# A change to a kernel

A Trainium2 kernel in raw Bass. Each change is traced through the code before it is run; then its result is given, and at the end why.

## The inputs

From the reference program:

~~~python
D_MODEL = 1024
BATCH = 1
SEQ = 1024
DEPTH = 1
GRID_W = 64
CTX_LEN = 256
MIX_DIM = D_MODEL
ATT_DIM = MIX_DIM // 2
CONV_DIM = MIX_DIM - ATT_DIM
HEAD_DIM = 64
N_HEADS = ATT_DIM // HEAD_DIM
NA_ROWS = 8
NA_COLS = 16
CONV_WIDTH = 31
D_FF = 4 * D_MODEL
IN_PROJ_DIM = 3 * ATT_DIM + 2 * CONV_DIM
N_MOD = 6
ROPE_BASE = 10000.0
EPS = 1e-6
MEM_LEN = 256
N_HEADS_MLA = 8
QK_NOPE_DIM = 64
QK_ROPE_DIM = 32
QK_HEAD_DIM = QK_NOPE_DIM + QK_ROPE_DIM
V_HEAD_DIM = 64
Q_LORA_RANK = 3 * D_MODEL // 8
KV_LORA_RANK = D_MODEL // 4
MLA_WIDTH = N_HEADS_MLA * V_HEAD_DIM
CONV_WIDTH_2 = D_MODEL // 2
CONV_K = 3
N_HEADS_MEM = 4
MEM_HEAD_DIM = 128
MEM_WIDTH = N_HEADS_MEM * MEM_HEAD_DIM
N_BRANCH = 3
Q_BLOCK = 128
IN_SIZES = (Q_LORA_RANK, KV_LORA_RANK, QK_ROPE_DIM,
            CONV_WIDTH_2, CONV_WIDTH_2, CONV_WIDTH_2,
            MEM_WIDTH,
            MLA_WIDTH, CONV_WIDTH_2, MEM_WIDTH,
            N_BRANCH * D_MODEL)
IN_WIDTH = sum(IN_SIZES)
def setup_inputs(seed=0):
    out = dict(first_inputs(seed))
    for name, value in second_inputs(seed + 1).items():
        if name != "x":
            out[name + "_2"] = value
    return out
def setup_inputs(seed=0):
    import zlib
    import numpy as np
    out = dict(_drawn_inputs(seed))
    spreads = {}
    factors = {'ctx': 2.682,
     'norm1_g': 8.0,
     'norm2_g': 5.147,
     'dw_bias': 8.0,
     'conv_ln_g': 8.0,
     'conv_ln_b': 8.0,
     'rpb': 6.693,
     'b_gate_2': 4.6,
     'q_norm_g_2': 8.0,
     'kv_norm_g_2': 7.921,
     'q_head_g_2': 8.0,
     'k_head_g_2': 8.0,
     'mem_norm_g_2': 8.0,
     'mem_q_g_2': 8.0,
     'mem_k_g_2': 8.0,
     'conv_b_2': 6.959}
    for name, (base, spread) in spreads.items():
        noise = np.random.default_rng([zlib.crc32(name.encode()), seed]).standard_normal(out[name].shape)
        drawn = base * np.exp(spread * noise) if base else spread * noise
        out[name] = __import__('jax').numpy.asarray(drawn.astype(out[name].dtype))
    for name, factor in factors.items():
        out[name] = (out[name] * factor).astype(out[name].dtype)
    return out
~~~

## The kernel

This version passes the check below. Parts that the changes do not touch are left out, as marked.

~~~python
import collections
import itertools
from contextlib import ExitStack
import numpy as np
import concourse.bass as bass
from concourse import mybir
F32 = mybir.dt.float32
F32R = mybir.dt.float32r
I32 = mybir.dt.int32
ALU = mybir.AluOpType
ACT = mybir.ActivationFunctionType
AX = mybir.AxisListType.X
P = 128
T = 1024
# ... lines 15 to 18 left out
CTX = 256
# ... lines 20 to 22 left out
HEADS = 8
HD = 64
NA_R, NA_C = 8, 16
# ... lines 26 to 28 left out
K_ROWS, K_COLS = 12, 32
# ... lines 30 to 34 left out
NOPE = 64
# ... lines 36 to 71 left out
SHARED = {tag: (kind, stages[:i]) for kind, stages in KINDS.items() for i, (tag, _) in enumerate(stages)}
# ... lines 73 to 76 left out
def build(nc, x_t, ctx_t, mem_t, w_ada, w_ada_late, units, small, rope_c, rope_s, na_bias, positions, out, x_spill,
          rs_spill, v_spill):
    def sbuf_map():
        at = (nc.sbuf_base + 63) // 64 * 64
        return at, at + 43 * 1024 + 512
    base, arena = sbuf_map()
    def fixed(name, shape, offset, dt=F32):
        return nc.alloc_sbuf_tensor_at(name, [P, *shape], dt, offset=base + offset)
    def place(name, shape, kib, dt=F32):
        return nc.alloc_sbuf_tensor_at(name, [P, *shape], dt, offset=arena + int(kib * 1024))
    KIB = 1024
# ... lines 88 to 90 left out
    tmp = fixed("tmp", [4, T], 24 * KIB)
    ident = fixed("ident", [P], 40 * KIB)
    ones = fixed("ones", [P], 40 * KIB + 512)
# ... lines 94 to 96 left out
    def sp_(name, n=1, k=0):
        return par[:, SMALL[name] + k:SMALL[name] + k + n]
# ... lines 99 to 102 left out
    eps_col = der[:, 107:108]
# ... lines 104 to 156 left out
    k_h = place("k_h", [HEADS, T], 64)
# ... lines 158 to 164 left out
    k_turned = place("k_turned", [T], 92)
# ... lines 166 to 201 left out
    aux = nc.alloc_psum_tensor("aux", [P, T], F32)
# ... lines 203 to 205 left out
    def sem(name):
        tag, _, what = name.partition("_")
        if tag in SHARED:
            name = f"{SHARED[tag][0]}_{what}"
        if name not in sems:
            sems[name] = nc.alloc_semaphore(name)
        return sems[name]
    def reach(e, name, value):
        tag, _, what = name.partition("_")
        if tag in SHARED:
            kind, before = SHARED[tag]
            value = value + sum(COUNTS.get(f"{t}_{what}", n) for t, n in before)
        e.wait_ge(sem(name), value)
# ... lines 219 to 228 left out
        def add(self, name, n=1):
# ... lines 230 to 237 left out
        pe.matmul(dst, wh, xh, start=first, stop=False)
        pe.matmul(dst, wh, xl, start=False, stop=False)
        return pe.matmul(dst, wl, xh, start=False, stop=last)
# ... lines 241 to 303 left out
    QTR = T // 4
    assert QTR == CTX
    def packed_sums(pe, dst, src, rows=P):
# ... lines 307 to 314 left out
    def column_sums(pe, tag, src, nk, width, rows=P, ready=None):
        for k in range(nk):
            reach(pe, f"{tag}_sq", k + 1)
            for lo in range(0, width, HALF):
                n = min(HALF, width - lo)
                last = pe.matmul(aux[0:rows, lo:lo + n], ones[0:rows, 0:rows], src(k)[:, lo:lo + n],
# ... lines 321 to 334 left out
    def rms_act(e, ch, tag, src, nk, width, n, scale_from_ready=None, tmp=tmp, rs=3, root=True):
# ... lines 336 to 342 left out
        if root:
            root_act(e, tag, tmp[:, rs, 0:width], aux[:, 0:width], n, eps_col)
    def root_act(e, tag, dst, src, n, eps):
        e.activation(dst, src, ACT.Sqrt, scale=1.0 / n, bias=eps).then_inc(sem(f"{tag}_root"), 1)
    def inverse_dve(e, tag, k, root):
        reach(e, f"{tag}_root", k)
        e.reciprocal(root, root).then_inc(sem(f"{tag}_rs"), 1)
        reach(e, f"{tag}_rs", k)
    def rms_pe(e, tag, nk, width, tmp=tmp):
        column_sums(e, tag, lambda k: tmp[:, k % 2], nk, width)
    def rms_dve(e, ch, tag, width, tmp=tmp, rs=3):
        inverse_dve(e, tag, 1, tmp[:, rs, 0:width])
    def norm_act(e, ch, tag, nk, width, hi, scale, bias, func=ACT.Identity, tmp=tmp):
# ... lines 356 to 361 left out
    def norm_dve(e, ch, tag, nk, width, src, hi, lo, tmp=tmp, rs=None):
# ... lines 363 to 366 left out
        for k in range(nk):
            if k >= 2:
                reach(e, f"{tag}_lo", k - 1)
            e.tensor_tensor(tmp[:, k % 2, 0:width], src(k), (tmp[:, 3] if rs is None else rs)[:, 0:width], ALU.mult)\
# ... lines 371 to 404 left out
    def ada_mod_dve(e, ch, g):
# ... lines 406 to 408 left out
        bias = sp_("b_ada", 16).rearrange("p (s k) -> p s k", s=2)[:, :, 2 * g:2 * g + 2].unsqueeze(3).broadcast_to([P, 2, 2, 2])
        e.tensor_tensor(made, turned, bias, ALU.add).then_inc(sem("ada_mod"), 1)
        reach(e, "ada_mod", g + 1)
        gain = sp_("norm1", 2, 2 * g).unsqueeze(2).broadcast_to([P, 2, 2])
        ch(e.scalar_tensor_tensor(out=der[:, 64:80].rearrange("p (two k) -> p k two", two=2)[:, 2 * g:2 * g + 2],
                                  in0=two_streams(8 + 2 * g, 2), scalar=1.0, in1=gain, op0=ALU.add, op1=ALU.mult))
    def first_sums_pe(e):
        for k in range(KD):
            reach(e, "r1_sq", k + 1)
            for q in range(4):
                last = e.matmul(aux[32 * q:32 * q + 32, 0:QTR], ones[:, 0:32], tmp[:, k % 2, q * QTR:(q + 1) * QTR],
# ... lines 420 to 427 left out
    def first_norm_dve(e, ch):
# ... lines 429 to 431 left out
        inverse_dve(e, "r1", 1, tmp[:, 3, 0:QTR])
# ... lines 433 to 435 left out
        for k in range(KD):
            if k >= 2:
                reach(e, "n1_lo", k - 1)
            e.tensor_tensor(tmp[:, k % 2], x_sb[:, k], aux[:], ALU.mult).then_inc(sem("n1_nm"), 1)
# ... lines 440 to 445 left out
    def first_pair_pe(e, pos):
# ... lines 447 to 463 left out
        spread(e, aux[:], tmp[:, 3, 0:QTR]).then_inc(sem("r1_spread"), 1)
# ... lines 465 to 475 left out
    def first_act(e):
        root_act(e, "r1", tmp[:, 3, 0:QTR], aux[:, 0:QTR], D, eps_col)
# ... lines 478 to 486 left out
    def constants_dve(e, ch):
        ch(e.memset(eps_col, EPS))
# ... lines 489 to 492 left out
        ch(e.tensor_scalar(qh_s, sp_("qh"), QK ** -0.5, None, ALU.mult))
        ch(e.tensor_tensor(both_g, sp_("final", 8), sp_("norm_2", 8), ALU.mult))
        ch(e.tensor_scalar(mq_s, sp_("mq"), P ** -0.5, None, ALU.mult))
# ... lines 496 to 513 left out
    def late_end_dve(e, ch):
        reach(e, "late_tr", 1)
        turned = late_turned.rearrange("p (n two) -> p n two", two=2)
        ch(e.tensor_tensor(mod_x[:, 16:16 + N_LATE], turned[:, :, 0], sp_("b_ada", N_LATE, 16), ALU.add))
        ch(e.scalar_tensor_tensor(out=a2, in0=mod_x[:, 32:40], scalar=1.0, in1=sp_("norm2", 8), op0=ALU.add, op1=ALU.mult))
    SWAP = [(i + 16) % 32 for i in range(32)]
    def proj1_pe(e, pos):
# ... lines 521 to 531 left out
        def turn_v(j):
# ... lines 533 to 536 left out
            for t in range(TT):
                e.transpose(aux[:, t * P:(t + 1) * P], tmp[:, 2 + j % 2, t * P:(t + 1) * P], ident[:])
# ... lines 539 to 563 left out
    def proj1_act(e, pos, ch):
        def v_out_act(j):
            reach(e, "v_tr", j + 1)
            if j >= 2:
                reach(e, f"v_spill{j % 2}", 16)
            copy(e, v_out[:, j % 2], aux[:].rearrange("p (t c) -> p t c", c=P)).then_inc(sem("v_turned"), 1)
            reach(e, "v_turned", j + 1)
            e.dma_start(v_spill[j].rearrange("(t p) c -> p t c", p=P), v_out[:, j % 2]).then_inc(sem(f"v_spill{j % 2}"), 16)
# ... lines 572 to 666 left out
    class Attention:
        def __init__(self, tag, heads, nkeys, bufs, score, v_of, store, bias=None, extra=None, beside_pe=None, beside_dve=None,
# ... lines 669 to 671 left out
            self.tag, self.n, self.nkeys, self.nkt = tag, heads * TT, nkeys, nkeys // P
# ... lines 673 to 677 left out
        def pe(self, e, pos):
# ... lines 679 to 683 left out
            def turn(i):
# ... lines 685 to 689 left out
                for b in range(self.nkt):
                    last = e.transpose(aux[:, b * P:(b + 1) * P], self.prob[:, i % 2, b * P:(b + 1) * P], ident[:])
# ... lines 692 to 711 left out
        def act(self, e, pos, ch):
# ... lines 713 to 725 left out
            def move(i):
# ... lines 727 to 729 left out
                copy(e, self.prob_t[:, i % 2, 0:self.split], aux[:, 0:self.split * P].rearrange("p (b k) -> p b k", k=P))\
# ... lines 731 to 738 left out
        def dve(self, e, pos, ch):
# ... lines 740 to 757 left out
            def move(i):
                if self.nkt > self.split:
# ... lines 760 to 762 left out
                    e.tensor_copy(self.prob_t[:, i % 2, self.split:self.nkt],
                                  aux[:, self.split * P:self.nkt * P].rearrange("p (b k) -> p b k", k=P))\
# ... lines 765 to 785 left out
    NA_N = HEADS // 2 * TT
    def na_pe(e, pos):
        assert pos.use % 2 == 0
        def scores(i):
# ... lines 790 to 796 left out
            rows = [slice(0, 64), slice(64, 128)]
# ... lines 798 to 802 left out
            for s in range(2):
                e.matmul(region[:, s, 0:CTX], q_t[rows[s], j, q], k_ctx[rows[s], j], start=True, stop=True)
            for lo, n in ((0, 8), (8, 4)):
                for s in range(2):
                    at = CTX + lo * K_COLS
                    last = e.matmul(region[:, s, at:at + n * K_COLS].rearrange("p (r c) -> p r c", c=K_COLS),
                                    q_rot[j][rows[s], q], keys[rows[s], lo:lo + n], start=True, stop=True)
                    if lo:
                        last.then_inc(sem("na_scored"), 1)
        def turn(i):
            p = na_prob[:, i % 3]
            for s in range(2):
# ... lines 815 to 817 left out
                for b in range(4):
                    last = e.transpose(aux[:, s * HALF + b * P:s * HALF + (b + 1) * P], p[:, s, b * P:(b + 1) * P], ident[:])
# ... lines 820 to 858 left out
    def na_act(e, pos, ch):
# ... lines 860 to 864 left out
        def move(i, s):
# ... lines 866 to 868 left out
            copy(e, na_prob_t[:, i % 2, s, 0:4], aux[:, s * HALF:(s + 1) * HALF].rearrange("p (b k) -> p b k", k=P))\
# ... lines 870 to 954 left out
    def v_pair_load(e, j, cs):
        first = FIRST_COL[cs]
        for r in range(4):
            src = v_spill[j].rearrange("(g r c) f -> r c g f", r=4, c=W_GRID)[r, first:first + K_COLS]
# ... lines 959 to 968 left out
    def conv_tap(e, ch, n):
        j, k = divmod(n, TAPS)
        src, w = glu[:, j, k:k + T], sp_("dww", 1, j * TAPS + k)
        if k == 0:
            ch(e.tensor_scalar(conv[:, j], src, w, sp_("dwb", 1, j), ALU.mult, ALU.add))
# ... lines 974 to 984 left out
    def ln_mean_pe(e):
        reach(e, "conv_sum", 3)
        for lo in (0, HALF):
            last = e.matmul(region[:, 0, lo:lo + HALF], ones[:], conv_sum[:, lo:lo + HALF], start=True, stop=True)
        last.then_inc(sem("ln_sum"), 1)
    def ln_variance_pe(e):
        for j in range(4):
            reach(e, "ln_sq", j + 1)
            for q in range(4):
                last = e.matmul(aux[32 * q:32 * q + 32, 0:QTR], ones[:, 0:32], tmp_b[:, j, q * QTR:(q + 1) * QTR],
# ... lines 995 to 1007 left out
    def ln_dve(e, pos, ch):
        inverse_dve(e, "lnv", 1, ln_scale[:])
        reach(e, "ln_spread", 1)
        norm_dve(e, ch, "lnn", 4, T, lambda k: conv[:, k], mixc_hi, mixc_lo, tmp_b, pv_flat)
    def ln_act(e, pos, ch):
# ... lines 1013 to 1017 left out
        e.dma_start(pos_i[RR], positions.partition_broadcast(P - NOPE)).then_inc(sem("pos_ld"), 16)
        reach(e, "ln_sqmm", 1)
        root_act(e, "lnv", ln_scale[:], aux[:, 0:QTR], 512, eps_col)
        norm_act(e, ch, "lnn", 4, T, mixc_hi, lambda k: sp_("ln_g", 1, k), lambda k: sp_("ln_b", 1, k), ACT.Silu, tmp_b)
    class Joined:
        def __init__(self, a, b):
            self.parts = a, b
        def __getitem__(self, at):
            rows, k, cols = at
            return self.parts[k // 4][rows, k % 4, cols]
# ... lines 1028 to 1060 left out
    def r2_sums_pe(e, h):
        reach(e, "r2_acc", 6)
        reach(e, "r2_sq", 8 + h)
        for q in range(4):
            t = slice(h * HALF + q * P, h * HALF + (q + 1) * P)
            rows = slice(32 * q, 32 * q + 32)
            e.matmul(aux[rows, h * HALF:h * HALF + P], ones[:, 0:32], tmp[:, 2, t], start=True, stop=False)
            last = e.matmul(aux[rows, h * HALF:h * HALF + P], ones[:, 0:32], tmp[:, 1, t], start=False, stop=True)
# ... lines 1069 to 1075 left out
    def out1_dve(e, pos, ch):
# ... lines 1077 to 1107 left out
        def inverse(h):
            inverse_dve(e, "r2", h + 1, tmp[:, 3, h * P:(h + 1) * P])
# ... lines 1110 to 1131 left out
    table_spill = [v_spill[n, 0:HALF].rearrange("(p a) c -> p (a c)", p=P - NOPE) for n in (1, 2)]
    def sine_act(e, which):
        dst = (sine_at, angle[0])[which]
        reach(e, "angle", which + 1)
        e.activation(dst[RR], angle[2][RR], ACT.Sin).then_inc(sem("table"), 1)
        reach(e, "table", which + 1)
        e.dma_start(table_spill[which], dst[RR]).then_inc(sem("pos_ld"), 16)
    def out1_act(e, pos, ch):
# ... lines 1140 to 1156 left out
        def root(h):
            reach(e, "r2_sqmm", h + 1)
            root_act(e, "r2", tmp[:, 3, h * P:(h + 1) * P], aux[:, h * HALF:h * HALF + P], D, eps_col)
# ... lines 1160 to 1177 left out
    def angle_dve(e, ch, step):
        base, turns, rest = (x[RR] for x in angle)
        c1 = 6.28125
        c2 = float(np.float32(np.round((TWO_PI - c1) * 2 ** 21) / 2 ** 21))
        c3 = float(TWO_PI - c1 - c2)
        magic = 1.5 * 2 ** 23
        which, n = divmod(step - 2, 7)
        quarter, shift = [(0.0, 0.0), (0.25, np.pi / 2)][max(which, 0)]
        if step == 0:
            reach(e, "pos_ld", 16)
            ch(e.tensor_copy(base, pos_i[RR]))
        elif step == 1:
            ch(e.tensor_scalar(base, base, par[RR, SMALL["invf"]:SMALL["invf"] + 1], None, ALU.mult))
        elif n == 0:
            ch(e.tensor_scalar(turns, base, 1.0 / TWO_PI, quarter, ALU.mult, ALU.add))
        elif n == 1:
            ch(e.tensor_scalar(turns, turns, magic, magic, ALU.add, ALU.subtract))
        elif n == 2:
# ... lines 1196 to 1198 left out
        elif n == 3:
            ch(e.scalar_tensor_tensor(out=rest, in0=turns, scalar=-c2, in1=rest, op0=ALU.mult, op1=ALU.add))
        elif n == 4:
            ch(e.scalar_tensor_tensor(out=rest, in0=turns, scalar=-c3, in1=rest, op0=ALU.mult, op1=ALU.add))
        elif n == 5:
            ch(e.tensor_scalar(rest, rest, shift, 3.1415925, ALU.add, ALU.min))
        elif n == 6:
# ... lines 1206 to 1210 left out
    def mlp_pe(e, pos):
# ... lines 1212 to 1239 left out
        for g in range(1, MLP_GROUPS):
            for i in range(2):
                def set_free():
# ... lines 1243 to 1245 left out
                    elif i:
# ... lines 1247 to 1250 left out
    def tiles_pe(e, g):
        c, added, made = tile_chunk(g), 8 * (g - 2), FF_TILES + 8 * g
        near, far = slice(0, HALF), slice(HALF, T)
        def products(d, t, ks):
            at, s, cols = chunk_of(c + d)
            wh, wl = w_hi[at, s, cols], w_lo[at, s, cols]
# ... lines 1257 to 1285 left out
    def mlp_act(e, pos, ch, high):
# ... lines 1287 to 1349 left out
        for d in range(KD):
# ... lines 1351 to 1358 left out
            e.activation(nf_sum[:, 1 if d else 3], x1[:, d], ACT.Square, scale=sp_("final", 1, d)).then_inc(sem("nf_sq"), 1)
# ... lines 1360 to 1436 left out
    nf_a, nf_b = tmp[:, 3, 0:QTR], tmp[:, 3, QTR:2 * QTR]
    def nf_sums_pe(e):
        reach(e, "nf_acc", 14)
        packed_sums(e, aux[:, 0:QTR], nf_sum[:, 2]).then_inc(sem("nf_sqmm"), 1)
        packed_sums(e, aux[:, HALF:HALF + QTR], nf_sum[:, 3]).then_inc(sem("nf_sqmm"), 1)
# ... lines 1442 to 1477 left out
    def nf_dve(e, pos, ch):
        reach(e, "nf_sqmm", 2)
        e.tensor_scalar(nf_a, aux[:, 0:QTR], 1.0 / D, EPS, ALU.mult, ALU.add).then_inc(sem("nf_a"), 1)
        reach(e, "nf_a", 1)
        e.scalar_tensor_tensor(out=nf_b, in0=nf_a, scalar=EPS * D, in1=aux[:, HALF:HALF + QTR],
                               op0=ALU.mult, op1=ALU.add).then_inc(sem("nf_b"), 1)
        inverse_dve(e, "nf", 1, nf_b)
# ... lines 1485 to 1491 left out
    RR = slice(NOPE, P)
    LATS = NQL + NKVL
    lat_sums = {"rq": (range(NQL), aux[:, 0:QTR]), "rk": (range(NQL, LATS), aux[:, HALF:HALF + QTR])}
    lat_scale = place("lat_scale", [2, QTR], 94)
    def lat_pe(e, pos):
        def sums(tag):
            blocks, dst = lat_sums[tag]
            reach(e, "lat_sq", blocks[-1] + 1)
            for q in range(4):
                for i in blocks:
                    last = e.matmul(dst[32 * q:32 * q + 32], ones[:, 0:32], lat_sq[:, i, q * QTR:(q + 1) * QTR],
# ... lines 1503 to 1508 left out
        for i, (n, k) in enumerate(LAGGED):
# ... lines 1510 to 1524 left out
            elif n == 1:
# ... lines 1526 to 1538 left out
    def lat_act(e, pos, ch):
        def root(n, tag, blocks):
            reach(e, f"{tag}_mm", 1)
            root_act(e, tag, lat_scale[:, n], lat_sums[tag][1], P * blocks, eps_col)
# ... lines 1543 to 1555 left out
        norm_act(e, ch, "nq", NQL, T, ql_hi, lambda k: sp_("qn", 1, k), None)
# ... lines 1557 to 1559 left out
        copy(e, k_pe[RR], region[RR, use % 2]).then_inc(free[use % 2], 1)
        norm_act(e, ch, "nk", NKVL, T, kvl_hi, lambda k: sp_("kvn", 1, k), None)
    def lat_dve(e, pos, ch):
        r = RR
# ... lines 1564 to 1568 left out
        ch(e.memset(q_table[0:NOPE], 1.0))
        ch(e.tensor_copy(q_table[NOPE:QK], cos2[NOPE:QK]))
# ... lines 1571 to 1574 left out
        inverse_dve(e, "rq", 1, lat_scale[:, 0])
        reach(e, "rq_spread", 1)
        norm_dve(e, ch, "nq", NQL, T, lambda k: q_lat[:, k], ql_hi, ql_lo, rs=pv_flat)
        inverse_dve(e, "rk", 1, lat_scale[:, 1])
        reach(e, "rk_spread", 1)
        norm_dve(e, ch, "nk", NKVL, T, lambda k: kv_lat[:, k], kvl_hi, kvl_lo, rs=pv_flat)
    def k_turn_dve(e, ch, h):
        r, step = RR, h - 1
        if step == 0:
            ch(e.tensor_scalar(k_turned[r], k_pe[r], sp_("khr")[r], None, ALU.mult))
        elif step == 1:
            ch(e.stream_shuffle(tmp[r, 1], k_turned[r], SWAP))
        elif step == 2:
            ch(e.tensor_tensor(tmp[r, 1], tmp[r, 1], sin2[r], ALU.mult))
        elif step == 3:
            ch(e.tensor_tensor(k_turned[r], k_turned[r], cos2[r], ALU.mult))
        elif step == 4:
            ch(e.tensor_tensor(k_turned[r], k_turned[r], tmp[r, 1], ALU.add))
    class Head:
        def __init__(self, unit, off, last_of_unit, x, nk, m, rows, made, dst, finish, ready=None, before=None,
                     width=T):
            self.unit, self.off, self.last_of_unit, self.x, self.nk, self.m = unit, off, last_of_unit, x, nk, m
            self.rows, self.made, self.dst, self.finish, self.ready, self.before = rows, made, dst, finish, ready, before
            self.width = width
            self.packed = width == T
# ... lines 1600 to 1611 stand in the diff
            reach(e, f"wide_ld{h % 2}", 16 * (h // 2 + 1))
        def pe(self, e, pos, meanwhile=None):
            tag = self.tag
            def sums(h):
                reach(e, f"{tag}_sq", h + 1)
                if h >= 2:
                    reach(e, f"{tag}_root", h - 1)
                rows, bank, width = self.heads[h].rows, (h % 2) * HALF, self.heads[h].width
                src = tmp[0:rows, 2 + h % 2]
                if self.wide:
                    for a in range(2):
                        for q in range(4):
                            at = (2 * q + a) * P
                            last = e.matmul(aux[32 * q:32 * q + 32, bank:bank + P], half_ones[0:rows, a], src[:, at:at + P],
                                            start=(a == 0), stop=(a == 1))
                elif self.heads[h].packed:
                    last = packed_sums(e, aux[:, bank:bank + QTR], src, rows)
                else:
                    last = e.matmul(aux[:, bank:bank + width], ones[0:rows], src[:, 0:width], start=True, stop=True)
                last.then_inc(sem(f"{tag}_ss"), 1)
            def spread_scale(h):
                if self.heads[h].packed:
# ... lines 1634 to 1636 left out
                    spread(e, pv_flat, self.scale_at[:, h % 2]).then_inc(sem(f"{tag}_spread"), 1)
            for h, head in enumerate(self.heads):
# ... lines 1639 to 1644 left out
                if h >= 2 and not self.wide:
                    spread_scale(h - 2)
            n = len(self.heads)
            sums(n - 1)
            if not self.wide:
                spread_scale(n - 2)
            if meanwhile:
                meanwhile()
            if not self.wide:
                spread_scale(n - 1)
        def act(self, e, pos, ch):
            tag = self.tag
# ... lines 1657 to 1672 stand in the diff
                    e.wait_ge(unit_done, head.unit + 1)
                else:
                    parts += 1
                    reach(e, f"{tag}_part", parts)
                if h >= 2:
                    reach(e, f"{tag}_ss", h - 1)
                if head.before:
                    head.before(e, h)
                copy(e, head.dst[0:head.made], region[0:head.made, use % 2, 0:head.width]).then_inc(free[use % 2], 1)
# ... lines 1682 to 1684 left out
                s = min(head.made, head.rows)
                e.activation(tmp[0:s, 2 + h % 2, 0:head.width], head.dst[0:s], ACT.Square).then_inc(sem(f"{tag}_sq"), 1)
            root(len(self.heads) - 1)
        def dve(self, e, pos, ch, beside=None):
            tag = self.tag
            def finish(h):
                packed = self.heads[h].packed
                if self.wide:
                    self.reach_wide(e, h)
                elif packed:
                    reach(e, f"{tag}_spread", sum(x.packed for x in self.heads[:h + 1]))
                rs = self.wide[h % 3] if self.wide else pv_flat if packed else self.scale_at[:, h % 2]
                self.heads[h].finish(e, ch, self.heads[h].dst, rs)
                e.sem_inc(sem(f"{tag}_sc"), 1)
# ... lines 1699 to 1705 stand in the diff
                    beside(e, ch, h)
            for h in range(len(self.heads) - late, len(self.heads)):
                finish(h)
    def scaled(gain, rows=P):
        def finish(e, ch, dst, rs):
            ch(e.scalar_tensor_tensor(out=dst[0:rows], in0=dst[0:rows], scalar=gain[0:rows], in1=rs[0:rows],
                                      op0=ALU.mult, op1=ALU.mult))
        return finish
    def q_finish(e, ch, dst, rs):
        scaled(qh_s)(e, ch, dst, rs)
        ch(e.tensor_tensor(dst, dst, q_table[:], ALU.mult))
    def k_finish(e, ch, dst, rs):
        scaled(sp_("kh"), NOPE)(e, ch, dst, rs)
        ch(e.tensor_tensor(dst[RR], k_turned[RR], rs[RR], ALU.mult))
    def k_before(e, h):
# ... lines 1721 to 1726 stand in the diff
    ] + [
# ... lines 1728 to 1734 stand in the diff
        for g in range(4):
            use = pos.next_use()
            last = project_tokens(e, use, kvl_hi, kvl_lo, NKVL, range(2 * g, 2 * g + 2), HALF,
                                  lambda w, k: w[:, s, k * HALF:(k + 1) * HALF])
            last.then_inc(unit_done if g == 3 else sem("uv_part"), 1)
    def uv_act(e, pos, ch):
        for g in range(4):
            use = pos.next_use()
            reach(e, "hd_sc", 2 * HEADS - 1 if g == 3 else HEADS + 4)
# ... lines 1744 to 1749 left out
            if g == 1:
                reach(e, "hd_sc", HEADS + 1)
                e.wait_ge(unit_done, UNIT0["uv"])
                copy(e, q_hi[:, 0], q_h[:, 0]).then_inc(sem("qk_hi"), 1)
                copy(e, k_hi[:, 0], k_h[:, 0]).then_inc(sem("qk_hi"), 1)
    assert UNIT0["uv"] % 2 == 1
    q_hi = fixed("q_hi", [2, T], 8 * KIB, F32R)
    k_hi = fixed("k_hi", [2, T], 16 * KIB, F32R)
    q_lo = place("q_lo", [HEADS, T], 0, F32R)
    k_lo = place("k_lo", [HEADS, T], 64, F32R)
    MLA_N = HEADS * TT // 2
    probs = [prob, prob_odd]
    def mla_pe(e, pos):
# ... lines 1763 to 1775 left out
        def turn(i, s):
            reach(e, "mla_prob", 2 * i + s + 1)
            for half in range(2):
                if s or i:
                    reach(e, "mla_pt", 4 * i + 2 * s + half - 1)
                for b in range(4 * half, 4 * half + 4):
                    last = e.transpose(aux[:, b * P:(b + 1) * P], probs[i % 2][:, s, b * P:(b + 1) * P], ident[:])
# ... lines 1783 to 1802 left out
    def mla_act(e, pos, ch):
# ... lines 1804 to 1814 left out
        def move(i, s, half):
# ... lines 1816 to 1818 left out
            copy(e, prob_t[:, s, 4 * half:4 * half + 4], aux[:, half * HALF:half * HALF + HALF].rearrange("p (b k) -> p b k", k=P))\
                .then_inc(sem("mla_pt"), 1)
        for i in range(MLA_N + 1):
# ... lines 1822 to 1826 left out
            if i < MLA_N:
                exps(i, 1)
                h = i // 4 + 1
                if i % 4 == 0 and h < HEADS:
                    hi(h, q_h, q_hi)
                if i % 4 == 1 and h < HEADS:
                    hi(h, k_h, k_hi)
        pos.use += 2 * MLA_N
    def mla_dve(e, pos, ch):
        def low(h, n):
            full, high, below = ((q_h, q_hi, q_lo), (k_h, k_hi, k_lo))[n]
# ... lines 1838 to 1852 left out
        def store(i):
            h = i // 4
            rows = slice(64 * (h % 2), 64 * (h % 2) + 64)
            reach(e, "mla_summed", 2 * i + 2)
            for s in range(2):
                t = 2 * (i % 4) + s
                last = e.tensor_copy(o_heads[rows, h // 2, t * P:(t + 1) * P], pv[64 * s:64 * s + 64, i % 2, 0:P])
# ... lines 1860 to 1865 left out
        for i in range(MLA_N + 2):
# ... lines 1867 to 1874 left out
            if i < MLA_N:
                maxes(i, 1)
                h = i // 4 + 1
                if i % 4 == 1 and h < HEADS:
                    low(h, 0)
                if i % 4 == 2 and h < HEADS:
# ... lines 1881 to 1883 left out
    turned = [aux[:], pv_flat]
# ... lines 1885 to 1903 left out
    def gate_dve(e, pos, ch, tag, src=None):
# ... lines 1905 to 1926 left out
    def branch_act(e, pos, ch, b, behind=None):
        u0 = UNIT0[f"br{b}"]
        for p in range(4):
            for dd in range(2):
# ... lines 1931 to 1934 left out
                e.activation(tmp[:, dd], region[:, use % 2], ACT.Sigmoid, bias=sp_("b_gate", 1, 8 * b + 2 * p + dd))\
# ... lines 1936 to 1939 left out
    def branch_dve(e, pos, ch, b, first=False, behind=None, ahead=None):
# ... lines 1941 to 1963 left out
    far_f32 = fixed("far_f32", [4, HALF], 32 * KIB)
# ... lines 1965 to 1978 left out
    def far_lows_dve(e, tag, sums_at, k):
        far_hi, far_lo = sums_at
        for n, (which, slot) in enumerate(FAR_ORDER):
# ... lines 1982 to 1988 left out
    def far_act(e, tag, sums_at, k):
        for n, (which, slot) in enumerate(FAR_ORDER):
            reach(e, f"{tag}_made", 3 * k + n + 1)
            copy(e, sums_at[0][which][:, k], far_f32[:, slot]).then_inc(sem(f"{tag}_hi"), 1)
    def last_sum_dve(e, ch, tag, sums_at, ks=range(4)):
# ... lines 1994 to 2013 left out
    def beside_branch_dve(e, ch, p):
# ... lines 2015 to 2017 left out
        elif p == 2:
            last_sum_dve(e, ch, "far", br_far)
    def beside_branch_act(e, p):
# ... lines 2021 to 2023 left out
        elif p == 3:
# ... lines 2025 to 2032 left out
    class Pair:
        def __init__(self, chunk, number, blocks, diff, loads, banks, before, x_sums, tag, work):
            self.c, self.n, self.blocks, self.diff, self.loads = chunk, number, blocks, diff, loads
            self.banks, self.before, self.tag, self.work = banks, before, tag, work
# ... lines 2037 to 2050 left out
    def add_pair_chunks(pair, free_of, ends=(None, None)):
# ... lines 2052 to 2054 left out
        for j, (src, load, step) in enumerate([(a11, l11, None), (a11, None, s + 3), (a21, None, s + 2), (pair.diff, None, s + 1),
# ... lines 2056 to 2070 left out
    set_x = (aux[:, 0:HALF], aux[:, HALF:], region[:, 1, 0:HALF])
# ... lines 2072 to 2074 left out
    def tile_bank(g, d):
        if d % 2 == 0:
            return pv_flat
        return aux[:] if g % 2 else region[:, 0]
# ... lines 2079 to 2118 left out
    wide_banks = [(aux[:, 0:HALF], aux[:, HALF:], pv[:, 0]), (region[:, 0, 0:HALF], region[:, 0, HALF:], region[:, 1, 0:HALF])]
# ... lines 2120 to 2137 left out
    def pair_pe(e, pair, banks_free=None):
        for j in range(7):
            e.wait_ge(chunk_ready, pair.done(j))
            if j == 0 and pair.before is not None:
                e.wait_ge(second_sum, pairs[pair.before].summed(5))
                e.wait_ge(near_end, pair.before + 1)
# ... lines 2144 to 2157 left out
            at, s, cols = chunk_of(pair.c + j)
            wh, wl = w_hi[at, s, cols], w_lo[at, s, cols]
# ... lines 2160 to 2167 left out
    def part_pe(e, pos, c):
# ... lines 2169 to 2171 left out
        at, s, cols = chunk_of(c)
        wh, wl = w_hi[at, s, cols], w_lo[at, s, cols]
# ... lines 2174 to 2181 left out
    def highs_act(e):
        def high(upto):
            while high.next < min(upto, N_CHUNKS):
                c, at = chunks[high.next], chunk_of(high.next)
# ... lines 2186 to 2191 left out
                copy(e, w_hi[at], c.src).then_inc(sem("chunk_hi"), 1)
# ... lines 2193 to 2237 left out
    def mlp_blocks_sp(e):
        for s, u, half, freed in block_loads:
            if freed is not None:
                e.wait_ge(chunk_ready, freed + 1)
            elif s == 5:
# ... lines 2243 to 2246 left out
    def chunks_pool(e):
        for pair in cv_pairs:
            pair_pool(e, pair)
        for p, pair in enumerate(br_pairs):
# ... lines 2251 to 2300 left out
    def cv_dve(e, pos, ch):
# ... lines 2302 to 2304 left out
        for j in range(4):
            w = lambda k: sp_("cw", 1, 3 * j + k)
# ... lines 2307 to 2320 left out
            ch(e.tensor_scalar(res, z_pad[:, 0:T], w(0), sp_("cb", 1, j), ALU.mult, ALU.add))
# ... lines 2322 to 2347 left out
    def last_branch_act(e, pos, high):
        for p in range(4):
            pair = br_pairs[p]
            bias = [sp_("b_gate", 1, 8 + 2 * p + dd) for dd in range(2)]
# ... lines 2352 to 2386 left out
    mem_scale = head_scale
    tmp_m = place("tmp_m", [4, CTX], 80)
    mem_heads = Heads("mh", [
        Head(UNIT0["mkq"] + h, 0, True, (h2_hi, h2_lo), KD, P, P, P, q_mem[:, h], scaled(mq_s)) for h in range(MH)
    ] + [
        Head(UNIT0["mkq"] + MH + h, 0, True, (hm_hi, hm_lo), KD, P, P, P, m_k[:, h], scaled(sp_("mk")),
# ... lines 2393 to 2402 left out
    def mem_sums_pe(e):
        reach(e, "mem_sum", 2 * KD - 1)
        e.matmul(aux[:, 0:CTX], ones[:], mem_sum[:, 0], start=True, stop=True).then_inc(sem("mem_mm"), 1)
# ... lines 2406 to 2439 left out
    def x3_dve(e, ch, j):
        reach(e, f"x3_ld{j // 4}", 32 if j < 4 else 16)
        ch(e.scalar_tensor_tensor(out=x3[:, j], in0=x3[:, j], scalar=sp_("final", 1, j), in1=rs1_again[:],
# ... lines 2443 to 2447 left out
    def out2_act(e, pos, ch):
        e.wait_ge(chunk_done, LAST_PAIR_END)
        for h in range(2):
            e.dma_start(x3[:, 4 * h:4 * h + 4], x_spill[:, 4 * h:4 * h + 4]).then_inc(sem(f"x3_ld{h}"), 16)
            if h == 0:
                e.dma_start(rs1_again[:], rs_spill.rearrange("q t -> (q t)").partition_broadcast(P)).then_inc(sem("x3_ld0"), 16)
# ... lines 2454 to 2478 left out
    with nc.Block() as block:
        @block.sync
        def _(sp):
# ... lines 2482 to 2528 left out
            for s in range(2):
                sp.sem_inc(raw_loaded[s], 16 * SKIPPED_UNITS // 2)
                sp.wait_ge(chunk_ready, slot_free(s))
                load(UNIT0["lat"] + s, s)
            sp.wait_ge(chunk_done, mlp_pairs[-1].done(6))
            sp.dma_start(sin2[RR], table_spill[0]).then_inc(sem("pos_ld"), 16)
            sp.dma_start(cos2[RR], table_spill[1]).then_inc(sem("pos_ld"), 16)
            load_range(UNIT0["lat"] + 2, UNIT0["uk"])
            loads = iter(range(UNIT0["uk"], UNIT0["uk"] + 6))
            for h in range(2 * HEADS):
                qk_heads.spread_sp(sp, h)
                if h in (2, 4, 6, 8, 11, 14):
                    u = next(loads)
                    sp.wait_ge(unit_split, u - 1)
                    load(u, u % 2)
            load_range(UNIT0["uk"] + 6, UNIT0["cv"])
            for u in range(UNIT0["cv"], UNIT0["br1"] + 2):
                if u - UNIT0["cv"] in (2, 3):
                    sp.wait_ge(unit_done, UNIT0["cv"])
                else:
                    sp.wait_ge(unit_split, u - 1 if u < UNIT0["cv"] + 2 else u - 3)
                sp.wait_ge(raw_loaded[u % 2], 16 * (u // 2))
# ... lines 2551 to 2561 left out
        def _(pool):
# ... lines 2563 to 2575 left out
            pool.memset(ones[:], 1.0).then_inc(sem("consts"), 1)
# ... lines 2577 to 2594 left out
            reach(pool, "mla_scored", HEADS * TT)
# ... lines 2596 to 2603 left out
        def _(act):
# ... lines 2605 to 2612 left out
            act.activation(silu_wide[:].rearrange("p k (n two) -> p k n two", two=2),
                           sp_("c", 16).rearrange("p (k two) -> p k two", two=2).unsqueeze(2).broadcast_to([P, KD, 16, 2]),
# ... lines 2615 to 2621 left out
            rms_act(act, ch, "rc", lambda k: ctx_sb[:, k], KD, CTX, D, rs=2)
# ... lines 2623 to 2641 left out
            reach(act, "hd_sc", 2 * HEADS)
# ... lines 2643 to 2646 left out
            root_act(act, "rm", tmp_m[:, 3], aux[:, 0:CTX], D, eps_col)
            norm_act(act, ch, "nm", KD, CTX, hm_hi, lambda k: sp_("memn", 1, k), None, tmp=tmp_m)
# ... lines 2649 to 2667 left out
        def _(dve):
# ... lines 2669 to 2672 left out
            rms_dve(dve, ch, "rc", CTX, rs=2)
            norm_dve(dve, ch, "nc", KD, CTX, lambda k: ctx_sb[:, k], hc_hi, hc_lo, rs=tmp[:, 2])
# ... lines 2675 to 2753 left out
def _pad(a, width=1024):
    return np.concatenate([a, np.zeros((*a.shape[:-1], width - a.shape[-1]), np.float32)], axis=-1)
def _features(v):
    return np.ascontiguousarray(v.reshape(-1, P).T)
def _weight_units(a):
# ... lines 2759 to 2764 left out
    for g in range(8):
        tiles = _blocks(w2[HALF * g:HALF * (g + 1)], 4, P)
        parts += [w1[4 * g:4 * g + 4], np.concatenate([tiles[0::2], tiles[1::2]], axis=-1)]
    at = np.cumsum([0, 384, 256, 32, 512, 512, 512, 512, 512, 512, 512, 3072])
    col = lambda i: w_in2[:, at[i]:at[i + 1]]
    pe_cols = np.concatenate([np.zeros((1024, NOPE), np.float32), col(2), col(2)], axis=1)
    parts += [_blocks(col(0), 8, P), _blocks(col(1), 8, P), _blocks(pe_cols, 8, P)]
    uq = a["w_uq_2"][0].reshape(384, HEADS, QK)
    uq = np.concatenate([uq, uq[:, :, 80:96], uq[:, :, 64:80]], axis=2).reshape(384, HEADS * P)
    uq = _blocks(uq, NQL, P)
    parts += [_pad(np.concatenate(list(uq[i:i + 2]), axis=-1))[None] for i in (0, 2, 4, 6)]
    ukv = a["w_ukv_2"][0].reshape(256, HEADS, 128)
    uk = np.concatenate([ukv[:, :, 0:64], np.zeros((256, HEADS, ROPE), np.float32)], axis=2).reshape(256, HEADS * QK)
    uk = _blocks(uk, NKVL, QK)
    parts += [_pad(np.concatenate(list(uk[i:i + 3]), axis=-1))[None] for i in (0, 3, 6)]
    parts.append(_blocks(np.ascontiguousarray(ukv[:, :, 64:128]).reshape(256, 512), NKVL, 512))
    r = _blocks(col(10), 8, P)
    def branch(b, w):
        br = _blocks(w[0], 4, P)
        out = []
        for p in range(4):
            out += [r[8 * b + 2 * p], r[8 * b + 2 * p + 1], np.concatenate([br[2 * p], br[2 * p + 1]], axis=-1)]
# ... lines 2787 to 2797 left out
    parts.append(np.stack(cvs, axis=1).reshape(16, P, 1024))
    parts.append(branch(1, a["w_br_conv_2"]))
    parts.append(_blocks(a["w_out_2"][0], 8, P))
    return np.concatenate(parts)
def _late_modulation(w):
    return np.ascontiguousarray(w[:, 2048:].reshape(KD, P, 32, P).transpose(2, 1, 0, 3)).reshape(32, P, 1024)
def _small(a):
    rows = lambda v: np.concatenate([v.reshape(-1), np.zeros(P - v.size, np.float32)])[:, None]
    invf = (np.float32(10000.0) ** (-np.arange(0, ROPE, 2, dtype=np.float32) / np.float32(ROPE))).astype(np.float32)
    inv_col, sign_col = np.zeros((P, 1), np.float32), np.zeros((P, 1), np.float32)
    inv_col[NOPE:, 0] = np.concatenate([invf] * 4)
    sign_col[NOPE:, 0] = ([-1.0] * 16 + [1.0] * 16) * 2
    qh, kh = a["q_head_g_2"].reshape(-1), a["k_head_g_2"].reshape(-1)
    c2 = np.stack([a["c"].reshape(KD, P), a["c_ctx"].reshape(KD, P)], axis=-1)
    cols = {
        "c": c2.transpose(1, 0, 2).reshape(P, 16), "b_ada": _features(a["b_ada"][0]),
        "norm1": _features(a["norm1_g"][0]), "norm2": _features(a["norm2_g"][0]), "final": _features(a["final_g"]),
        "norm_2": _features(a["norm_g_2"][0]), "memn": _features(a["mem_norm_g_2"][0]),
        "ln_g": _features(a["conv_ln_g"][0]), "ln_b": _features(a["conv_ln_b"][0]), "dwb": _features(a["dw_bias"][0]),
        "dww": a["dw_kernel"][0].reshape(TAPS, 4, P).transpose(2, 1, 0).reshape(P, 4 * TAPS),
        "b_gate": _features(a["b_gate_2"][0]), "qn": _features(a["q_norm_g_2"][0]), "kvn": _features(a["kv_norm_g_2"][0]),
        "qh": rows(np.concatenate([qh, qh[80:96], qh[64:80]])),
        "kh": rows(kh),
        "khr": rows(np.concatenate([np.zeros(NOPE, np.float32), kh[NOPE:], kh[NOPE:]])),
        "cw": a["conv_w_2"][0].reshape(3, 4, P).transpose(2, 1, 0).reshape(P, 12), "cb": _features(a["conv_b_2"][0]),
        "mq": rows(a["mem_q_g_2"]), "mk": rows(a["mem_k_g_2"]), "invf": inv_col, "sign": sign_col,
    }
    return np.ascontiguousarray(np.concatenate([cols[n] for n in SMALL], axis=1))
def _tokens(x):
    return np.ascontiguousarray(x.T.reshape(KD, P, -1).transpose(1, 0, 2))
def _grid_tables():
    n = HD // 4
    inv = (np.float32(10000.0) ** (-np.arange(n, dtype=np.float32) / np.float32(n))).astype(np.float32)
    t = np.arange(T)
    pos = np.stack([t // W_GRID, t % W_GRID]).astype(np.float32)
    ang = (pos[:, None, :] * inv[None, :, None]).astype(np.float32).astype(np.float64)
    c, s = np.cos(ang), np.sin(ang)
    c = np.concatenate([c, c], axis=1).reshape(64, T)
    s = np.concatenate([-s, s], axis=1).reshape(64, T)
    return np.concatenate([c, c]).astype(np.float32), np.concatenate([s, s]).astype(np.float32)
def _window_bias(rpb):
    out = np.empty((HEADS // 2, 2, 3, P, 2, K_ROWS, K_COLS), np.float32)
    for rb in range(2):
        for n, cb in enumerate([0, 1, 3]):
# ... lines 2842 to 2847 left out
            rows = np.where(inside, kr - qr + NA_R - 1, 0)
            cols = np.where(inside, kc - qc + NA_C - 1, 0)
            for h in range(HEADS):
                b = np.where(inside, rpb[h][rows, cols], np.float32(-1.0e30))
                out[h // 2, rb, n, :, h % 2] = b.reshape(P, K_ROWS, K_COLS)
    return out.reshape(-1, P, 2, WIN)
def kernel(**inputs):
# ... lines 2855 to 2872 left out
    v_spill = nc.dram_tensor("v_spill", (4, T, P), F32).ap()
    build(nc, *args, out, spill, rs_spill, v_spill)
# ... lines 2875 to 2877 left out
~~~

## The check

Each version is built for the chip and then run in the instruction-level simulator with its race detector on. The run must end, and the outputs must be finite and agree with the reference within bounds. A version can fail by a data race, a semaphore race, a deadlock, NaN or inf, wrong values, a read of memory that it has not written, or a refusal by the build. The simulator fills memory that was never written with NaN and refuses most reads of bytes that still belong to an earlier tile.

## Change 1, to the kernel above

~~~diff
--- before.py
+++ after.py
@@ -1600,12 +1600,14 @@
     class Heads:
         def __init__(self, tag, heads, scale, wide=None):
             self.tag, self.heads, self.scale_at, self.wide = tag, heads, scale, wide
+        def factors(self, h):
+            return self.scale_at[:, h % 4] if self.wide else self.scale_at[:, h % 2]
         def spread_sp(self, e, h):
             reach(e, f"{self.tag}_rs", h + 1)
+            line = v_spill[0, 8 * h:8 * h + 8]
+            e.dma_start(line, self.scale_at[0:P:16, h % 4]).then_inc(sem("wide_st"), 16)
             if h >= 3:
                 reach(e, f"{self.tag}_sc", h - 2)
-            line = v_spill[0, 8 * h:8 * h + 8]
-            e.dma_start(line, self.scale_at[0:P:16, h % 2, 0:P]).then_inc(sem("wide_st"), 16)
             reach(e, "wide_st", 16 * (h + 1))
             e.dma_start(self.wide[h % 3][:], line.rearrange("a c -> (a c)").partition_broadcast(P)).then_inc(sem(f"wide_ld{h % 2}"), 16)
         def reach_wide(self, e, h):
@@ -1657,16 +1659,17 @@
             parts = 0
             def root(h):
                 reach(e, f"{tag}_ss", h + 1)
-                if h >= 2:
-                    if self.wide:
-                        self.reach_wide(e, h - 2)
-                    elif self.heads[h - 2].packed:
+                if self.wide:
+                    if h >= 4:
+                        reach(e, "wide_st", 16 * (h - 3))
+                elif h >= 2:
+                    if self.heads[h - 2].packed:
                         reach(e, f"{tag}_spread", sum(x.packed for x in self.heads[:h - 1]))
                     else:
                         reach(e, f"{tag}_sc", h - 1)
                 bank = (h % 2) * HALF
                 n = P if self.wide else QTR
-                root_act(e, tag, self.scale_at[:, h % 2, 0:n], aux[:, bank:bank + n], self.heads[h].rows, eps_col)
+                root_act(e, tag, self.factors(h), aux[:, bank:bank + n], self.heads[h].rows, eps_col)
             for h, head in enumerate(self.heads):
                 use = pos.next_use()
                 if head.last_of_unit:
@@ -1699,7 +1702,7 @@
             late = 2 if self.wide else 1
             for h in range(len(self.heads)):
                 pos.next_use()
-                inverse_dve(e, tag, h + 1, self.scale_at[:, h % 2, 0:P if self.wide else QTR])
+                inverse_dve(e, tag, h + 1, self.factors(h))
                 if h >= late:
                     finish(h - late)
                 if beside:
@@ -1721,6 +1724,7 @@
         e.activation(tmp[NOPE:QK, 2 + h % 2], k_pe[NOPE:QK], ACT.Square).then_inc(sem("kpe_sq"), 1)
     half_ones = place("half_ones", [2, 32], 178.5)
     head_scale = fixed("head_scale", [2, QTR], 24 * KIB)
+    head_factors = fixed("head_factors", [4, P], 24 * KIB)
     qk_heads = Heads("hd", [
         Head(UNIT0["uq"] + h // 2, (h % 2) * NQL * P, h % 2 == 1, (ql_hi, ql_lo), NQL, P, QK, P, q_h[:, h], q_finish,
              ready=(lambda e, k: reach(e, "nq_lo", k + 1)) if h == 0 else None) for h in range(HEADS)
@@ -1728,7 +1732,7 @@
         Head(UNIT0["uk"] + h // 3, (h % 3) * NKVL * QK, h % 3 == 2 or h == HEADS - 1, (kvl_hi, kvl_lo), NKVL, QK, QK, NOPE,
              k_h[:, h], k_finish, ready=(lambda e, k: reach(e, "nk_lo", k + 1)) if h == 0 else None,
              before=k_before if h < 2 else None) for h in range(HEADS)
-    ], head_scale, wide=[place(f"head_wide{n}", [T], at) for n, at in enumerate([168, 172, 140])])
+    ], head_factors, wide=[place(f"head_wide{n}", [T], at) for n, at in enumerate([168, 172, 140])])
     def uv_pe(e, pos):
         e.wait_ge(unit_split, UNIT0["uv"] + 1)
         s = UNIT0["uv"] % 2
~~~

### Trace

**Step 1. The hunks in order.**
- `Heads.factors`: new accessor, `scale_at[:, h % 4]` when wide, otherwise `scale_at[:, h % 2]`.
- `spread_sp`: the store to `v_spill[0, 8h:8h+8]` moves ahead of the `_sc` wait and reads slot `h % 4`. The load into `wide[h % 3]` still increments `wide_ld{h % 2}`.
- `act.root`: the wide branch loses `self.reach_wide(e, h - 2)` and gains `reach(e, "wide_st", 16 * (h - 3))` from h = 4. The output is now `self.factors(h)`.
- `dve`: the reciprocal works on `self.factors(h)`.
- `head_factors` is `[4, P]` F32 at 24 KiB, over `head_scale`, and is passed to `qk_heads` only.

**Step 2. Bytes and shapes.** `head_factors` takes 4·128·4 = 2048 bytes per partition. `head_scale` takes 2·256·4 = 2048 bytes, the same range inside `tmp[:, 0]` (24 to 28 KiB). The squares use `tmp` slots 2 and 3, and `k_turn_dve` uses `tmp[r, 1]`, so neither touches it. In the wide case `factors(h)` is [128, 128], and the root reads `aux[:, bank:bank + 128]`; these match. `scale_at[0:P:16, h % 4]` has 8 partitions of 128 elements, and `line` has 8 rows of 128; these match too. In the 32-row packing, every sixteenth partition gives two rows per quadrant, as in the old slice.

For `mem_heads` the accessor gives `head_scale[:, h % 2]`, all 256 columns, which is what `0:QTR` covered. Its root waits keep their old content under `elif h >= 2`.

**Step 3. Who wrote the newly used bytes before?** The old slots covered bytes 0–511 and 1024–1535. The new ones also cover 512–1023 and 1536–2047. The earlier users visible in the latent norm access `tmp[:, k % 2, 0:width]` with width T, so one access spans old and new bytes alike. Whatever ordered root(0) after those accesses orders all 2048 bytes, because roots 1, 2 and 3 follow root(0) on ScalarE. Nothing new is exposed.

**Step 4. Reuse of a factor slot.** Can root(4) overwrite slot 0 while store 0 still reads it? Root(4) waits for `wide_st` ≥ 16·1. Root(5) waits for 32, and root(15) for 192, which is twelve stores, numbers 0 to 11; slot 15 % 4 = 3 was last read by store 11.

Could these counts be filled by a later store? `spread_sp(h)` waits for `wide_st` ≥ 16·(h+1) before its load, and the next store is issued after that on SP. Only one store is therefore in flight, and each multiple of 16 is exact. Reciprocal h−4 precedes store h−4 through `_rs`. The slot reuse is sound.

**Step 5. Reuse of the wide buffers.** Load 3 writes `wide[0]`, which finish(0) reads. SP waits for `_sc` ≥ 1, and finish(0) supplies it. Load 15 waits for `_sc` ≥ 13, from finish(12). The wait now stands after the store but still before the load, and the store needs none of it. The DRAM lines are distinct for each h, and each load waits for its own store. This hunk holds.

**Step 6. What did the removed wait also order?** `wide_ld` has two semaphores. Loads 0, 2, 4… all increment `wide_ld0`, and `reach_wide(h)` waits for `16 * (h // 2 + 1)`. The question is whether load h has landed before load h+2 is issued.

In the earlier version, root(2) waited for `wide_ld0` ≥ 16. Reciprocal 2 needs root 2, `spread_sp(2)` needs `_rs` ≥ 3, and so load 2 came after load 0 had completed. For a middle head, root(8) waited for `wide_ld0` ≥ 16·4, that is load 6.

In the new version:
- ScalarE: root(2) waits only for `_ss` ≥ 3, since h < 4. No wide wait remains.
- VectorE: trip 2 runs `inverse_dve(…, 3, factors(2))` and only then finish(0), which is the first wait on `wide_ld0`. Trips 0 and 1 have no finish, as `late` = 2.
- SP: `spread_sp(2)` waits for `_rs` ≥ 3, issues store 2, skips the `_sc` wait because h < 3, waits for `wide_st` ≥ 48, then issues load 2 with +16 on `wide_ld0`.

No link in that chain contains the completion of load 0. Store completion does not prove that load 0 has landed.

**Step 7. Does queue order supply the missing link?** Both loads are issued from SP. In its DMA engines page, the Trainium skill states that completion is not FIFO per issuing engine, and that two DMAs in flight sharing one semaphore can fill each other's count before the earlier one has fully landed. Finish(0) waits for `wide_ld0` ≥ 16 and reads `wide[0]`. Partial increments of loads 0 and 2 can together make 16. That wait can be met by different increments.

**Step 8. Do later trips regain the order?** For load 8, SP waits for `_sc` ≥ 6, from finish(5), which waited for load 5 on `wide_ld1`. Load 6 is waited for by finish(6), on VectorE trip 8 after reciprocal 8, so it need not be complete. Root(8) waits for `wide_st` ≥ 80, stores 0 to 4, which gives at most facts about earlier loads. Load 6 and load 8 can be in flight together on `wide_ld0`. At the end, load 15 waits for `_sc` ≥ 13 (finish(12)); load 13 on `wide_ld1` is awaited only by finish(13), after reciprocal 15. The gap is present throughout.

The weight loads between spreads wait for `unit_split`, and the matmuls of head h+2 wait for squares and roots; none of the printed lines there needs finish(h). Some PE and ScalarE lines are left out, but the printed parts of `root`, `dve` and `spread_sp` give no sign of another `wide_ld` wait.

**Step 9. Deadlock.** The new wait in root(4) needs store 0, which needs reciprocal 0 only. Root(15) needs store 11, which follows load 10, which needs finish(7) on trip 9 after reciprocal 9. That needs root 9, which is earlier on ScalarE. There is no cycle.

**Step 10. Weighing.** Slot reuse, buffer reuse, shapes and progress hold. The fault is the lost order between load h and load h+2 on a shared semaphore, from head 0 onward. A detector that follows ordering sees it whatever the timing. The read of `wide[0]` with an unlanded part is the consequence of the same ambiguous wait, so a plain data race ranks behind it. Values may well come out right in simulation. The forecast is a semaphore race at `wide_ld0`.

Verdict before the run: it fails with a semaphore race (chance of passing: 7 in 100).

### Result

The version failed with a semaphore race.

~~~text
SemaphoreRace: SP (I-694) increments semaphore 137:wide_ld0 from 16 to 32 and is not ordered after DVE (I-7777)'s wait for it >= 16, which can be met by SP (I-686) (incremented it to 16) and also by this update: on hardware the wait may pass after either.
~~~

## Trying a fix

Steps 6 to 8 found this fault. SP (I-686) is load 0 and SP (I-694) load 2, both on `wide_ld0`. DVE (I-7777) is `finish(0)`'s wait for 16, which the move to 32 may help to meet. SP must wait for load h-2 before issuing load h, for both parities.

~~~diff
--- before.py
+++ after.py
@@ -1610,4 +1610,6 @@
                 reach(e, f"{self.tag}_sc", h - 2)
             reach(e, "wide_st", 16 * (h + 1))
+            if h >= 2:
+                self.reach_wide(e, h - 2)
             e.dma_start(self.wide[h % 3][:], line.rearrange("a c -> (a c)").partition_broadcast(P)).then_inc(sem(f"wide_ld{h % 2}"), 16)
         def reach_wide(self, e, h):
~~~

Before load h, SP waits on `wide_ld{h % 2}` for 16 * (h // 2), exactly the loads already issued there. Load 2 is then ordered after the increment that `finish(0)` counts, and so on up to load 15. The wait needs only an issued DMA, so it adds no cycle and no bytes. ScalarE keeps its early roots. The remaining risk is an order that left-out lines drew from the removed ScalarE wait. Chance of passing: 88 in 100.

The patched version failed with a data race.

~~~text
RaceCondition: Single-core race (core 0)
WRITE(k_h_116) without proper synchronization with prior op READ(q_table_121) which is DVE instruction #903, but this WRITE is only synchronized with DVE instructions through #898.
Prior Instruction I-7864 : DVE TensorTensor wait:S[vector_step]>=232 out=[dt.float32@q_h_115_set+7168:[[8192, 128], [1, 1024]]] in=[dt.float32@q_h_115_set+7168:[[8192, 128], [1, 1024]], dt.float32@q_table_121_set:[[1024, 128], [1, 1024]]] op=AluOpType.mult  update:S[vector_step]++1
Current Instruction I-4237 : ACT Activation wait:S[heads_ss]>=13 out=[dt.float32@k_h_116_set+6144:[[8192, 64], [1, 1024]]] in=[dt.float32@region_set:[[2048, 64], [1, 1024]], 0, 1, 0] func=ActivationFunctionType.Copy  update:S[region_free_0]++1
~~~

### A second try, on top of the first

The first fault is gone; another shows that it hid. ACT I-4237 copies head 14 into slot 6 of `k_h` (offset 6144), over `q_table`. DVE I-7864 reads `q_table` in `finish(7)`: its output is slot 7 of `q_h`. Before the change root(12), likely issued before that copy, waited for load 10, and SP issued load 10 only after `_sc` >= 8, hence after `finish(7)`. Now root(12) waits for `wide_st` >= 144, so for store 8, which follows reciprocal 8 on DVE trip 8; `finish(7)` stands on trip 9. The copy's own `heads_ss` >= 13 adds nothing. The repair can give ScalarE the count 8 of `_sc` by root(12). Waiting for `_sc` >= h - 4 in each wide root restores that link for the other slots too, without the wait for load h-2.

~~~diff
--- before.py
+++ after.py
@@ -1665,4 +1665,6 @@
                     if h >= 4:
                         reach(e, "wide_st", 16 * (h - 3))
+                    if h >= 5:
+                        reach(e, f"{tag}_sc", h - 4)
                 elif h >= 2:
                     if self.heads[h - 2].packed:
~~~

Root(12) now waits for `_sc` >= 8, which `finish(7)` raises after its read of `q_table`, so the copy of head 14 is ordered after it. Root(h) needs `finish(h - 5)`, on VectorE trip h-3, which needs only earlier roots and load h-5: no cycle. All increments of `_sc` come from VectorE in order. What remains open is whether left-out lines used the landed load itself, or issue root(12) after that copy. Chance of passing: 86 in 100.

The patched version passed the check.

The run confirms the two patches together on the check; the patched version was not run on a chip. The SP wait cures the semaphore race but gives up overlap between loads h-2 and h. The `_sc` wait stands in roots 5 to 15, though the message shows one conflict: more order than shown necessary, and ScalarE again follows VectorE's finishes. The second cause guessed at left-out lines for root(12)'s place, marked "likely"; that the other slots need the link is unproven.

## Why change 1 failed

Two rules decide the case. By the Trainium skill's DMA engines page, two DMAs in flight on one semaphore can fill each other's count. And a removed wait takes with it every order that nothing else gives, also between accesses that share nothing with its buffer.

The trace explained the first. The second concerns bytes that `k_h` shares with `q_table`: a write over them must come after the last read by `q_finish`. Before the change one call, `self.reach_wide(e, h - 2)` in `root`, protected both. It placed load h-2 before reciprocal h, and through SP's `_sc` wait ahead of that load it told ScalarE that `finish(h - 5)` was over, given h at least 5.

Its substitute counts stores. Root(h) counts store h-4, which follows reciprocal h-4 and so vouches only for the finishes up to `finish(h - 7)`. Moving the store ahead of the `_sc` wait did not cause this: behind that wait, store h-4 would also have vouched only for `finish(h - 7)`.

A chip would be exposed to harm from the first fault, since `finish(0)` could read an unlanded part of `wide[0]` (not run).

The trace in hindsight. The forecast was right about the first fault. Step 6 decided it by following the removed wait through reciprocal to SP, and step 7 ruled out queue order. The recount agrees: root(8) formerly waited for 64, load 6; root(15) now waits for 192, stores 0 to 11; load 8 waits for `hd_sc` 6, which is `finish(5)`.

The trace missed the second fault. Step 6 asked what the removed wait also ordered, but followed the answer on the `wide_ld` semaphores alone; steps 3 to 5 examined the factor slots and wide buffers, not the other memory that ScalarE writes. The place of `q_table` is in no printed line, so the data race message had to supply it.

The first message settles the gap on `wide_ld0` at the first count, not the later pairs of step 8. Step 3 takes the ordering of root(0) from unprinted lines, and step 8 leans on partly omitted PE and ScalarE lines. The patched version passed with both waits together.

To carry over. When a change replaces a wait on a DMA load with a wait on a store or a slot, check whether the old wait also kept two loads on one semaphore from being in flight together, and trace the next increment of that semaphore back either to its consumer's wait or to the increments which that wait counts. The SP wait in the first patch takes the second way. Then list what else the waiting engine learned through the old wait, and check its later reads and writes, also those of memory that other tensors share.
